# A change to a kernel

A Trainium2 kernel in raw Bass. Each change is traced through the code before it is run; then its result is given, and at the end why.

## The inputs

From the reference program:

~~~python
D_MODEL = 1024
BATCH = 1
SEQ = 512
DEPTH = 2
DEC_BATCH = 8
DEC_SEQ = 8
PAST_LEN = 4096
PAGE_SIZE = 128
EPS = 1e-6
NEG_BIG = -1e30
D_PLE = 256
GROUP_WIDTH = D_MODEL // 4
A_HEADS = 4
A_DK = GROUP_WIDTH // A_HEADS
A_DV = GROUP_WIDTH // A_HEADS
A_WIDTH = A_HEADS * A_DV
A_CHUNK = 16
B_HEADS = 4
B_DK = GROUP_WIDTH // B_HEADS
B_DV = GROUP_WIDTH // B_HEADS
B_WIDTH = B_HEADS * B_DV
B_QKV = 2 * B_HEADS * B_DK + B_WIDTH
B_CONV = 4
B_CHUNK = 64
C_WIDTH = GROUP_WIDTH
C_CONV = 31
D_GROUPS = 4
D_WIDTH = GROUP_WIDTH
D_GC = D_WIDTH // D_GROUPS
POOL_WINDOWS = (2, 4, 8, 16)
POOL_BUF = 15
MIX_WIDTH = A_WIDTH + B_WIDTH + C_WIDTH + D_WIDTH
IN_SIZES = (A_HEADS * A_DK, A_HEADS * A_DK, A_WIDTH, A_WIDTH, B_QKV, B_WIDTH, B_HEADS, B_HEADS, 2 * C_WIDTH, D_WIDTH)
IN_COLS = 2 * A_HEADS * A_DK + 2 * A_WIDTH + B_QKV + B_WIDTH + 2 * B_HEADS + 2 * C_WIDTH + D_WIDTH
PEER_HEADS = 8
PEER_NKEYS = 128
PEER_N = PEER_NKEYS * PEER_NKEYS
PEER_DKEY = 128
PEER_TOPK = 16
~~~

The reference program's inputs, by name, type and shape:

~~~text
x_prompt: float32 [1, 512, 1024]
x_sample: float32 [8, 8, 1024]
state_hgrn: float32 [2, 8, 4, 64, 64]
state_gdn: float32 [2, 8, 4, 64, 64]
state_gdn_conv: float32 [2, 8, 3, 768]
state_conf_conv: float32 [2, 8, 30, 256]
state_pool: float32 [2, 8, 15, 256]
p_prompt: float32 [2, 1, 512, 256]
p_sample: float32 [2, 8, 8, 256]
norm_mix: float32 [2, 1024]
w_in: float32 [2, 1024, 2824]
hgrn_lb_logits: float32 [2, 256]
hgrn_norm: float32 [2, 256]
gdn_conv_w: float32 [2, 4, 768]
gdn_a_log: float32 [2, 4]
gdn_dt_bias: float32 [2, 4]
gdn_norm: float32 [2, 64]
conf_dw_w: float32 [2, 31, 256]
conf_dw_b: float32 [2, 256]
conf_ln_g: float32 [2, 256]
conf_ln_b: float32 [2, 256]
pool_w: float32 [2, 4, 64, 64]
pool_scale: float32 [2, 256]
w_out: float32 [2, 1024, 1024]
norm_ffn: float32 [2, 1024]
peer_wq: float32 [2, 1024, 1024]
peer_keys: float32 [2, 8, 2, 128, 64]
peer_u: float32 [2, 16384, 1024]
peer_v: float32 [2, 16384, 1024]
norm_ple: float32 [2, 1024]
ple_gate_w: float32 [2, 1024, 1024]
ple_proj_w: float32 [2, 256, 1024]
norm_final: float32 [1024]
~~~

## The kernel

This version passes the check below. Parts that the changes do not touch are left out, as marked.

~~~python
from contextlib import ExitStack
import numpy as np
import concourse.bass as bass
from concourse import mybir
F32 = mybir.dt.float32
F32R = mybir.dt.float32r
U32 = mybir.dt.uint32
ALU = mybir.AluOpType
ACT = mybir.ActivationFunctionType
AX = mybir.AxisListType.X
D = 1024
KT = D // 128
# ... lines 13 to 23 left out
NT = len(ROWS)
# ... lines 25 to 108 left out
    put["halves"] = s // 64 == t // 64
    tok = np.arange(TOK)
    put["carry"] = np.broadcast_to(np.where(tok < SEQ, tok % 128 != 0, tok % NS != 0), (128, TOK))
    put["iota"] = np.broadcast_to(t, (128, 128))
    windows = np.stack([np.where(t < 64, 2, 4), np.where(t < 64, 8, 16)], 1)
    put["inv_count"] = (1.0 / np.minimum(windows[:, :, None], np.arange(16) + 1)).reshape(128, 32)
    put["inv_window"] = 1.0 / windows
    put["eps"] = np.full((128, 1), EPS)
    put["sample_col"] = np.where(s < SAM, SEQ - DENSE0 + s, COL[SPLIT] - DENSE0 + s)
    put["gather_row"] = s * NKEYS * NKEYS
    at, parts, n = {}, [], 0
    for name, a in put.items():
        a = np.asarray(a, np.float32)
        at[name] = (n, a.shape[1])
        parts.append(a)
        n += a.shape[1]
    return at, np.ascontiguousarray(np.concatenate(parts, 1))
PARAMS = [("gain", 24), ("hnorm", 2), ("gnorm", 1), ("qconv", 24), ("cconv", 62), ("cbias", 2), ("cgain", 2),
          ("cshift", 2), ("pscale", 2), ("poolw", 128), ("alog", 4), ("dt", 4), ("logits", 4)]
PARW = sum(w for _, w in PARAMS)
class Counts:
    def __init__(self, known):
        self.known, self.now, self.marks = known, {}, {}
    def up(self, name, by, label):
        self.now[name] = self.now.get(name, 0) + by
        if label:
            assert label not in self.marks, label
            self.marks[label] = (name, self.now[name])
    def same(self, label, as_label):
        self.marks[label] = self.marks[as_label]
class Engine:
    def __init__(self, eng, name, counts):
        self.eng, self.name, self.counts, self.waited = eng, name, counts, {}
    def wait_ge(self, sem, value):
        if value > self.waited.get(id(sem), 0):
            self.waited[id(sem)] = value
            self.eng.wait_ge(sem, value)
    def did(self, ins, *label):
        self.counts.up(self.name, 1, label)
    def sent(self, name, ins, *label):
        self.counts.up(name, 16, label)
def trunk(nc, din, dout, gates_dram, gelus_dram, known):
    natural_dram = gelus_dram.rearrange("e n t -> (e n t)")[0:128 * NKEYS * NKEYS].rearrange("(p e) -> p e", p=128)
    dense_dram = nc.dram_tensor("dense_gelus", (NKEYS, NKEYS, DW), F32, kind="Internal").ap()
    gates_rows = gates_dram.rearrange("b r c t -> (b r c t)").rearrange("(g p b i t) -> g p b i t", g=NKEYS // GROUP, p=128, b=NBLK, i=GROUP)
    ctx = ExitStack()
    counts = Counts(known and known["marks"])
    sems = {}
    def sem(name):
        if name not in sems:
            sems[name] = ctx.enter_context(nc.semaphore(name))
        return sems[name]
    def at(*label):
        return 1 if known is None else known["marks"][label][1]
    def made(*label):
        return (sem("pe_done"), 1) if known is None else (sem(known["marks"][label][0]), at(*label))
    def count(name):
        return counts.now.get(name, 0)
    CAT, _ = constants()
    CONSTW = sum(w for _, w in CAT.values())
    place = {}
    def memory(scope, name, size, kind=F32):
        place.update(tensor=scope.enter_context(nc.sbuf_tensor(name, [128, size], kind)), at=0, size=size)
    PS = ctx.enter_context(nc.psum_tensor("banks", [128, 8, 512], F32))
    def region(*shape):
        n = int(np.prod(shape))
        a = place["tensor"][:, place["at"]:place["at"] + n]
        place["at"] += n
        assert place["at"] <= place["size"], (place["at"], place["size"])
        if len(shape) == 2:
            return a.rearrange("p (a b) -> p a b", a=shape[0])
        if len(shape) == 3:
            return a.rearrange("p (a b c) -> p a b c", a=shape[0], b=shape[1])
# ... lines 182 to 193 stand in the diff
    place["at"] = 0
    GSM = region(512)
    SST = region(4, SAM)
    HS = region(2, NB, 64)
    phase_x = ExitStack()
    memory(phase_x, "x", KT * TOK)
    XT = region(KT, TOK)
    place["at"] = 0
    GS = region(2, NB, 64)
    QKN = region(2, 8, 64)
    QDN = region(2, 4, 64)
    QKT = region(2, 4, 128)
    LB = region(2, 4, 128)
    place["at"] = 2 * NB * 64
    SQX = region(4, TOK)
    assert place["at"] <= KT * TOK - 2 * 4 * 128
    place["at"] = 0
    OH1 = region(2, 8, 128)
    OH2 = region(2, 8, 128)
    place["at"] = 0
    UA = region(4, D)
    phase = ExitStack()
    memory(phase, "mixers", MIXW)
    MIXT = region(KT, TOK)
    WFbase = place["at"]
    WF = region(NWF, D)
    WT = region(KT, TMW)
    Wbase = place["at"]
    ZQ = region(2, TOK)
    KF = region(2, TOK)
    LA = region(2, TOK)
    KD = region(2, TOK)
    LF = region(2, TOK)
    EL = region(2, TOK)
    GA = region(2, TOK)
    place["at"] = Wbase + KT * D
    GB = region(2, TOK)
    QR_AT = place["at"]
    QR = region(6, QW + NB * QWS)
    VT = region(NT, 256)
    BA = region(NT, 8)
    TMP = place["at"]
    CU = region(2, CW + NB * CWS)
    CS = region(2, TOK)
    CY = region(2, TOK)
    CQ = region(2, TOK)
# ... lines 240 to 245 stand in the diff
    QP = region(2, 2, TOK)
    HSP = region(5, 2, 128)
    KDT = region(2, 256)
    place["at"] = TMP + 7767
    ST = region(4, 4, 128)
    XC = region(6, TOK)
    place["at"] = TMP + 2560
    VM = region(4, NB, 64)
    place["at"] = WFbase
    DQ = region(NT, 4, 128)
    RH1 = region(NT, 4, 64)
    RH2 = region(NT, 4, 64)
    KDEC = region(NT, 4, 64)
    QDT = region(NT, 2, 128)
    GSP = region(2, 2, 128)
    XI = region(NT, 4, 128)
    W2T = region(NT, 2, 128)
    UU = region(2, 4, 64)
    GSQ = region(2, 128)
    GRT = region(2, 128)
    GON = region(2, 128)
    place["at"] = TMP + TMPW - KT * D
    WO = region(KT, D)
    place["at"] = TMP
    DA = region(NT, 4, 128)
    TI = region(NT, 4, 128)
    PI = region(RING, 4, 128)
    UM = region(4, NB, 64)
    UT = region(2, 128)
    place["at"] = TMP + 9815
    AM = region(RING, 4, 128)
    place["at"] = QR_AT
    HO = region(NT, 2, 128)
    HSQ = region(NT, 2, 128)
    HRT = region(2, 128)
    HON = region(2, 128)
    assert place["at"] <= QR_AT + 6 * (QW + NB * QWS)
    phase.close()
    phase = ExitStack()
    part = ExitStack()
    memory(part, "peer_scores", UNION)
    QT = region(HEADS, TOK)
    WQ = region(NWF, D)
    KEYS = region(HEADS, NKEYS)
    SCO = region(2, 2048)
    SV = region(256)
    SI = region(256).bitcast(U32)
    SIF = region(256)
    CAND = region(2048)
    CV = region(128)
    CI = region(128).bitcast(U32)
    CI2 = region(2, 128).bitcast(U32)
    CIF = region(2, 128)
    PICK = CAND
    IGT = region(3, 128)
    GSUM = region(16)
    part.close()
    memory(phase, "peer_gates", UNION)
    place["at"] = HEADS * TOK
    UC = region(2, D)
    place["at"] = 0
    GBUF = region(2, NKEYS, GBLK)
    place["at"] = UNION - 5 * D
    PICKSUM = region(D)
    GU = region(4, D)
    assert UNION - 5 * D >= 2 * NKEYS * GBLK
    memory(phase, "peer_x_parts", 2 * KT * TOK, F32R)
    XR = region(2, KT, TOK)
    memory(phase, "u_parts", 4 * D, F32R)
    UR = region(2, 2, D)
    stage_size = 4 * D + 2 * DW + 2 * 256 + 3 * PW3 + 4 * SLOTS + 4 * GSLOTS
    memory(phase, "u_stage", stage_size)
# ... lines 318 to 334 left out
    memory(phase, "ple_gap", UNION)
    SG = region(2, D)
    TP = region(2, D)
    memory(phase, "ple", KT * D + 2 * D + 2 * TOK + D)
# ... lines 339 to 345 left out
    memory(phase, "gated_parts", NVB * 2 * PW3, F32R)
    HR = region(NVB, 2, PW3)
    memory(phase, "gated", NVB * PW3)
    GE = region(NVB, PW3)
    memory(phase, "v_parts", NVB * 2 * D, F32R)
    VR = region(NVB, 2, D)
    memory(phase, "v_stage", NVB * D)
# ... lines 353 to 358 left out
    memory(phase, "high_n", 2 * D, F32R)
    HIGH_N = region(2, D)
    memory(phase, "parts_a", KT * TOK, F32R)
    PARTS_A = region(4, D)
    memory(phase, "high_c", UNION, F32R)
    place["at"] = HEADS * TOK
    HIGH_C = region(2, D)
    memory(phase, "x_parts_gap", 2 * KT * TOK)
    memory(phase, "u_raw", 4 * D)
    RAW_U = region(2, 2, D)
    memory(phase, "low_s", stage_size, F32R)
# ... lines 370 to 409 left out
    pe_done, act_done, dve_done, pool_done = sem("pe_done"), sem("act_done"), sem("dve_done"), sem("pool_done")
# ... lines 411 to 500 left out
    block = ctx.enter_context(nc.Block())
# ... lines 502 to 522 left out
        for L in range(DEPTH):
# ... lines 524 to 699 left out
        for L in range(DEPTH):
# ... lines 701 to 1283 left out
                turn(3 * L + 3, 2)
            ple_half(SAMPLE, 1)
            if L + 1 < DEPTH:
                turn(3 * L + 3, 3)
    @block.scalar
    def _(eng):
        act = Engine(eng, "act_done", counts)
        A = eng.activation
        def rms(u, i):
            R = ROWS[i]
            act.wait_ge(*(made("h", u, i) if u else made("x", i)))
            if i >= 2:
                if u == 3 * DEPTH:
                    act.wait_ge(*made("y_out", i - 2))
                else:
                    act.wait_ge(pe_done, at("filled", "xt", u, i - 2, 1))
            elif u and u % 3 == 0:
                act.wait_ge(pe_done, at("filled", "xt", u - 1, SAMPLE if i == 0 else 3, 1))
            act.did(A(XN[0:R, i % 2, :], H[0:R, i, :], ACT.Square, accum_out=SS[0:R, i:i + 1]).then_inc(act_done, 1))
            act.wait_ge(act_done, count("act_done"))
            act.did(A(SS[0:R, 5 + i:6 + i], SS[0:R, i:i + 1], ACT.Sqrt, scale=1.0 / D, bias=const("eps")[0:R]).then_inc(act_done, 1), "rms", u, i)
        def copy_out(label, dst, src_part, func=ACT.Copy, **kw):
            act.wait_ge(pe_done, at("filled", *label))
            b = bank(*label)
            act.did(A(dst, src_part(b), func, **kw).then_inc(act_done, 1), "drained", *label)
        def head_squares(L, i):
            R = ROWS[i]
            act.wait_ge(pe_done, at("filled", "ho", L, i))
            act.wait_ge(sem("qkv_stored"), at("qkv_out", L, 5))
            b = bank("ho", L, i).rearrange("p (c r) -> p c r", c=4)
            act.did(A(HO[:, i, :, 0:R], b[:, 0:2, 0:R], ACT.Copy).then_inc(act_done, 1))
            act.did(A(HSQ[:, i, :, 0:R], b[:, 0:2, 0:R], ACT.Square).then_inc(act_done, 1), "drained", "ho", L, i)
            counts.same(("h_sq", L, i), ("drained", "ho", L, i))
        def head_roots(L, i):
            R = ROWS[i]
            act.wait_ge(pe_done, at("filled", "h_ms", L, i))
            b = bank("h_ms", L, i).rearrange("p (c r) -> p c r", c=4)
            if i:
                act.wait_ge(dve_done, at("ha", L, i - 1))
            act.did(A(HRT[:, :, 0:R], b[:, 0:2, 0:R], ACT.Sqrt, scale=1.0 / 64, bias=const("eps")).then_inc(act_done, 1), "drained", "h_ms", L, i)
        def take(L, j):
            name = FM[j]
            c = int(name[-1])
            kind = name[:-1]
            if kind == "ca":
                return
            for part in "ps":
                label = ("z", L, j, part)
                act.wait_ge(pe_done, at("filled", *label))
                b = bank(*label)
                src = b[:, 0:HALF]
                pick = lambda t: t[:, c, 0:HALF] if part == "p" else t[:, c, HALF:TOK]
                if kind == "cb":
                    act.did(A(pick(CS), src, ACT.Sigmoid).then_inc(act_done, 1), "drained", *label)
                elif kind == "p":
                    for dst, piece, _, last in padded_parts(part, PX, c, PW, POOLB, PWS, b):
                        act.did(A(dst, piece, ACT.Copy).then_inc(act_done, 1), *(("drained",) + label if last else ()))
                elif kind == "k":
                    for dst, piece, _, last in padded_parts(part, QR, c, QW, BCONV - 1, QWS, b):
                        act.did(A(dst, piece, ACT.Copy).then_inc(act_done, 1), *(("drained",) + label if last else ()))
                elif kind == "f":
                    act.did(A(pick(LF), src, ACT.Sigmoid).then_inc(act_done, 1))
                    act.did(A(pick(KF), src, ACT.Sigmoid, scale=-1.0).then_inc(act_done, 1), "drained", *label)
                elif kind == "ga":
                    act.did(A(pick(GA), src, ACT.Sigmoid).then_inc(act_done, 1), "drained", *label)
                elif kind == "q":
                    act.did(A(pick(ZQ), src, ACT.Silu).then_inc(act_done, 1), "drained", *label)
                elif kind == "gb":
                    act.did(A(pick(GB), src, ACT.Silu).then_inc(act_done, 1), "drained", *label)
        act.wait_ge(sem("const_loaded"), at("consts"))
        for L in range(DEPTH):
            if L == 0:
                for i in range(NT):
# ... lines 1357 to 1363 stand in the diff
                R = ROWS[i]
                act.wait_ge(pe_done, at("filled", "zt", L, i))
                b = bank("zt", L, i)
                act.did(A(VT[0:R, i, :], b[0:R, 0:256], ACT.Copy).then_inc(act_done, 1))
                act.did(A(BA[0:R, i, :], b[0:R, 256:264], ACT.Copy).then_inc(act_done, 1), "drained", "zt", L, i)
            counts.same(("vt", L), ("drained", "zt", L, NT - 1))
            act.wait_ge(dve_done, at("hf", L))
            act.did(A(LF[:, :, :], LF[:, :, :], ACT.Ln).then_inc(act_done, 1), "hlog", L)
            act.did(A(GSM[:, 40:44], par("alog"), ACT.Exp).then_inc(act_done, 1), "ealog", L)
            act.wait_ge(dve_done, at("dtx", L))
            act.did(A(GSM[:, 20:40], GSM[:, 20:40], ACT.Exp).then_inc(act_done, 1), "dte", L)
            take(L, FM_FIRST)
            act.wait_ge(dve_done, at("cyc", L))
            act.did(A(CQ[:, :, :], CY[:, :, :], ACT.Square).then_inc(act_done, 1), "cvar_in", L)
            for c in range(2):
                for part, c0, c1 in (("p", 0, SEQ), ("s", SEQ, TOK)):
                    act.wait_ge(pe_done, at("filled", "py", L, c, part))
                    b = bank("py", L, c, part)
                    act.did(A(MIXT[:, 6 + c, c0:c1], b[:, 0:c1 - c0], ACT.Copy, scale=par("pscale")[:, c:c + 1]).then_inc(act_done, 1), "drained", "py", L, c, part)
            counts.same(("pout", L), ("drained", "py", L, 1, "s"))
            take(L, FM_FIRST + 1)
            act.wait_ge(dve_done, at("hla", L))
            act.did(A(EL[:, :, :], LA[:, :, :], ACT.Exp).then_inc(act_done, 1), "hel", L)
            act.wait_ge(dve_done, at("hdl", L))
            act.did(A(KD[:, :, :], KD[:, :, :], ACT.Exp).then_inc(act_done, 1), "hkde", L)
            for part, c0, c1 in (("p", 0, SEQ), ("s", SEQ, TOK)):
                act.wait_ge(pe_done, at("filled", "cvar", L, part))
                b = bank("cvar", L, part)
                act.did(A(CQ[:, 0, c0:c1], b[:, 0:c1 - c0], ACT.Sqrt, scale=1.0 / 256, bias=const("eps")).then_inc(act_done, 1), "drained", "cvar", L, part)
            act.wait_ge(dve_done, at("cyn", L))
            for c in range(2):
                act.did(A(MIXT[:, 4 + c, :], CY[:, c, :], ACT.Silu, scale=par("cgain")[:, c:c + 1],
                          bias=par("cshift")[:, c:c + 1]).then_inc(act_done, 1), *(("cout", L) if c == 1 else ()))
            act.wait_ge(dve_done, at("dte1", L))
            act.did(A(GSM[:, 20:40], GSM[:, 20:40], ACT.Ln).then_inc(act_done, 1), "dtl", L)
            act.did(A(GSM[:, BETA:BETA + 20].rearrange("p (i h) -> p i h", i=NT), BA[:, :, 0:4], ACT.Sigmoid).then_inc(act_done, 1), "beta", L)
            act.wait_ge(pool_done, at("q_zero", L))
            for c in range(2):
                for hh in range(2):
                    r = slice(64 * hh, 64 * hh + 64)
                    act.did(A(QP[r, c, hh, :], ZQ[r, c, :], ACT.Copy).then_inc(act_done, 1), *(("q_plain", L, c) if hh else ()))
            def unit_exp(u):
                l, c, T = unit_of(u)
                act.wait_ge(dve_done, at("e_in", L, u))
                v = halves(EE[:, u % 2], l, T)
                act.did(A(v[:, :, 0, :], v[:, :, 0, :], ACT.Exp, scale=-1.0).then_inc(act_done, 1))
                act.did(A(v[:, :, 1, :], v[:, :, 1, :], ACT.Exp).then_inc(act_done, 1), "e", L, u)
            def turned_out(i):
                R = ROWS[i]
                act.wait_ge(pe_done, at("filled", "kdt", L, i))
                b = bank("kdt", L, i)
                if i >= 2:
                    act.wait_ge(pe_done, at("filled", "hu", L, i - 2))
                act.did(A(KDT[0:R, i % 2, :], b[0:R, 0:256], ACT.Copy).then_inc(act_done, 1), "drained", "kdt", L, i)
            take(L, FM_FIRST + 2)
            for p in range(HUNITS // 2):
                if FM_FIRST + 3 + p < NFM:
                    take(L, FM_FIRST + 3 + p)
                if p < HUNITS // 2 - 1:
                    unit_exp(2 * p + 2)
                    unit_exp(2 * p + 3)
                if p == 0:
                    act.wait_ge(dve_done, at("betac", L))
                    act.did(A(GSM[:, LNB:LNB + 20], GSM[:, LNB:LNB + 20], ACT.Ln).then_inc(act_done, 1), "lnb", L)
            for c in range(6):
                act.wait_ge(dve_done, at("qr_ready", L, c))
                act.did(A(XC[:, c, :], XC[:, c, :], ACT.Silu).then_inc(act_done, 1), *(("xc", L) if c == 5 else ()))
            act.wait_ge(pe_done, at("w_in", L))
            act.wait_ge(act_done, at("xc", L))
            act.did(A(SQX, XC[:, 0:4, :], ACT.Square).then_inc(act_done, 1), "sqx", L)
            turned_out(0)
            turned_out(1)
            act.wait_ge(pe_done, at("filled", "ss", L))
# ... lines 1437 to 1441 left out
            for R, c0, c1 in tiles_columns(0, 4):
                act.did(A(GSM[0:R, EG + c0:EG + c1], b[0:R, c0:c1], ACT.Exp).then_inc(act_done, 1), *(("eg", L) if c0 else ()))
            act.did(A(GSM[:, TOTP:TOTP + 24], b[:, 64:88], ACT.Exp).then_inc(act_done, 1), "tot", L)
            act.wait_ge(dve_done, at("gdl", L))
            for R, c0, c1 in tiles_columns(EKD, 4):
                act.did(A(GSM[0:R, c0:c1], GSM[0:R, c0:c1], ACT.Exp).then_inc(act_done, 1), *(("ekd", L) if c0 > EKD else ()))
# ... lines 1448 to 1452 left out
            def decays(i):
                R = ROWS[i]
                act.wait_ge(dve_done, at("da_in", L, i))
                for h in range(4):
                    act.did(A(DA[0:R, i, h, 0:R], DA[0:R, i, h, 0:R], ACT.Exp, bias=GSM[0:R, GPB + 4 * i + h:GPB + 4 * i + h + 1]).then_inc(act_done, 1), *(("da", L, i) if h == 3 else ()))
                act.wait_ge(dve_done, at("drained", "gb", L, i))
                for h in range(4):
                    act.did(A(DQ[0:R, i, h, 0:R], DQ[0:R, i, h, 0:R], ACT.Exp, bias=GSM[0:R, NEG_G + 4 * i + h:NEG_G + 4 * i + h + 1]).then_inc(act_done, 1), *(("dq", L, i) if h == 3 else ()))
# ... lines 1461 to 1632 left out
            for pos, i in enumerate(TILES):
                for p in range(first, first + A_PAIRS[pos]):
                    if p == EXP_AT[pos]:
                        act.wait_ge(dve_done, at("gsub", L, i))
                        g = IGT[:, 2, 0:64] if i == SPLIT else IGT[:, 2, :]
                        act.did(A(g, g, ACT.Exp).then_inc(act_done, 1), "gexp", L, i)
# ... lines 1639 to 1713 left out
    def _(eng):
        pool = Engine(eng, "pool_done", counts)
        for L in range(DEPTH):
# ... lines 1717 to 1779 left out
            def low_u(n):
                pool.wait_ge(u_hi, LOADS * L + n + 1)
                raw, high, low = u_place(n)
                eng.tensor_tensor(low, raw, high.bitcast(F32), ALU.subtract).then_inc(u_low, 1)
# ... lines 1784 to 1810 left out
            pool.wait_ge(oh_ready, UNITS * L + 1)
            if L:
                pool.wait_ge(row_used, ALL_SLOTS * L)
            for g in range(STEPS):
                if g < 3:
                    for m in range(LEAD // 3 * g, LEAD // 3 * (g + 1)):
                        gather_natural(m)
                for m in slots_of_step(g + 1):
                    gather_row(m)
                    gather_natural(m + LEAD)
            for s in range(4):
                gather_row(GSLOTS + s)
            for i in range(2):
                pool.wait_ge(d_gelu[i], 16 * (NKEYS // 2) * (L + 1))
            for s in range(WEIGHTS_AHEAD):
                gather_weight(s)
            for s in range(4, SLOTS):
                gather_row(GSLOTS + s)
                gather_weight(s - 4 + WEIGHTS_AHEAD)
    @block.vector
    def _(eng):
        dve = Engine(eng, "dve_done", counts)
        TT, TS, STT = eng.tensor_tensor, eng.tensor_scalar, eng.scalar_tensor_tensor
        def scale(u, i):
            R = ROWS[i]
            dve.wait_ge(act_done, at("rms", u, i))
            dve.did(eng.reciprocal(SS[0:R, 10 + i:11 + i], SS[0:R, 5 + i:6 + i]).then_inc(dve_done, 1))
            dve.wait_ge(dve_done, count("dve_done"))
            dve.did(TS(XN[0:R, i % 2, :], H[0:R, i, :], SS[0:R, 10 + i:11 + i], None, ALU.mult).then_inc(dve_done, 1), "xn", u, i)
        def turned(u, i):
            R = ROWS[i]
            gain = par("gain")[:, (u % 3) * 8:(u % 3) * 8 + 8]
            for half in range(2):
                dve.wait_ge(pe_done, at("filled", "xt", u, i, half))
                b = bank("xt", u, i, half).rearrange("p (k r) -> p k r", k=4)
                dve.did(TT(XT[:, 4 * half:4 * half + 4, COL[i]:COL[i] + R], b[:, :, 0:R],
                           bc(gain[:, 4 * half:4 * half + 4], 2, R), ALU.mult).then_inc(dve_done, 1), "drained", "xt", u, i, half)
        def head_out(L, i, kind, RT, ON, gate, w, k0):
            R = ROWS[i]
            cols = slice(COL[i], COL[i] + R)
            dve.wait_ge(act_done, at("drained", kind + "_ms", L, i))
            dve.did(eng.reciprocal(RT[:, :, 0:R], RT[:, :, 0:R]).then_inc(dve_done, 1))
            dve.wait_ge(dve_done, count("dve_done"))
            if kind == "h":
                dve.wait_ge(act_done, at("drained", "ho", L, i))
                dve.did(TT(ON[:, :, 0:R], HO[:, i, :, 0:R], RT[:, :, 0:R], ALU.mult).then_inc(dve_done, 1))
            else:
                dve.wait_ge(pe_done, at("filled", "go", L, i))
                b = bank("go", L, i).rearrange("p (c r) -> p c r", c=4)
                dve.did(TT(ON[:, :, 0:R], b[:, 0:2, 0:R], RT[:, :, 0:R], ALU.mult).then_inc(dve_done, 1), "drained", "go", L, i)
            dve.wait_ge(dve_done, count("dve_done"))
            for c in range(2):
                dve.did(STT(MIXT[:, k0 + c, cols], ON[:, c, 0:R], w[:, c:c + 1], gate[:, c, cols], ALU.mult, ALU.mult).then_inc(dve_done, 1), *((kind + "a", L, i) if c == 1 else ()))
        def add_h(L, i, half, label, u):
            R = ROWS[i]
            dve.wait_ge(pe_done, at("filled", label, L, i, half))
            b = bank(label, L, i, half)
            hs = H[0:R, i, half * 512:(half + 1) * 512]
            dve.did(TT(hs, hs, b[0:R, :], ALU.add).then_inc(dve_done, 1), "drained", label, L, i, half)
            if half == 1:
                counts.same(("h", u, i), ("drained", label, L, i, half))
        dve.wait_ge(sem("const_loaded"), at("consts"))
        dve.wait_ge(sem("params_loaded"), at("params", 0))
        lg = par("logits")
        for L in range(DEPTH):
            if L == 0:
                for i in range(NT):
                    scale(0, i)
                    if i:
                        turned(0, i - 1)
            turned(3 * L, NT - 1)
            if L == 0:
                dve.did(eng.memset(LBV[:, 0:2], 0.0).then_inc(dve_done, 1))
# ... lines 1884 to 1899 stand in the diff
            for c in range(2):
                ja, jb = FM.index(f"ca{c}"), FM.index(f"cb{c}")
                for part in "ps":
                    dve.wait_ge(act_done, at("drained", "z", L, jb, part))
                    dve.wait_ge(pe_done, at("filled", "z", L, ja, part))
                    b = bank("z", L, ja, part)
                    for dst, piece, cols, last in padded_parts(part, CU, c, CW, CCONV - 1, CWS, b):
                        gate = CS[:, c, cols] if cols.stop <= SEQ else sam(CS, c)
                        dve.did(TT(dst, piece, gate, ALU.mult).then_inc(dve_done, 1), *(("drained", "z", L, ja, part) if last else ()))
                counts.same(("cu_ready", L, c), ("drained", "z", L, ja, "s"))
            for c in range(2):
                dve.wait_ge(sem(f"cu{c}_loaded"), at("cu", L, c))
            dve.wait_ge(dve_done, count("dve_done"))
            for j in range(CCONV):
                for c in range(2):
                    w = par("cconv")[:, c * CCONV + j:c * CCONV + j + 1]
                    for out, src in ((CY[:, c, 0:SEQ], CU[:, c, j:j + SEQ]),
                                     (sam(CY, c), CU[:, c, CW:].rearrange("p (b w) -> p b w", b=NB)[:, :, j:j + NS])):
                        if j == 0:
                            dve.did(TS(out, src, w, par("cbias")[:, c:c + 1], ALU.mult, ALU.add).then_inc(dve_done, 1))
                        else:
                            dve.did(STT(out, src, w, out, ALU.mult, ALU.add).then_inc(dve_done, 1), *(("cmean_in", L) if (j, c) == (CCONV - 1, 1) and out.shape[-1] == NS else ()))
                dve.wait_ge(dve_done, count("dve_done"))
            for c in range(2):
                for part in "ps":
                    dve.wait_ge(act_done, at("drained", "z", L, FM.index(f"p{c}"), part))
                dve.wait_ge(sem(f"px{c}_loaded"), at("px", L, c))
            PXS = lambda t, a, b, r=slice(0, 128), c=slice(0, 2): t[r, c, a:b]
            PSS = lambda t, c, a, b, r=slice(0, 128): t[r, c, PW:].rearrange("p (b w) -> p b w", b=NB)[:, :, a:b]
            steps = [(PX, PA, 1), (PA, PB, 2), (PB, PA, 4), (PA, PB, 8)]
            for n, (src, dst, by) in enumerate(steps):
                lo = 2 * by - 1
                for c in range(2):
                    if n >= 2 and c == 0:
                        continue
                    dve.did(TT(dst[:, c, lo:PW], src[:, c, lo:PW], src[:, c, lo - by:PW - by], ALU.add).then_inc(dve_done, 1))
                    dve.did(TT(PSS(dst, c, lo, PWS), PSS(src, c, lo, PWS), PSS(src, c, lo - by, PWS - by), ALU.add).then_inc(dve_done, 1))
                dve.wait_ge(dve_done, count("dve_done"))
                c, r = n // 2, slice(64 * (n % 2), 64 * (n % 2) + 64)
                ic = const("inv_count")[r, 16 * c:16 * c + 16]
                iw = const("inv_window")[r, c:c + 1]
                dve.did(TT(CS[r, c, 0:16], dst[r, c, POOLB:POOLB + 16], ic, ALU.mult).then_inc(dve_done, 1))
                dve.wait_ge(dve_done, count("dve_done"))
                dve.did(TT(CS[r, c, 0:16], CS[r, c, 0:16], PX[r, c, POOLB:POOLB + 16], ALU.subtract).then_inc(dve_done, 1))
                dve.did(STT(CS[r, c, 16:SEQ], dst[r, c, POOLB + 16:PW], iw, PX[r, c, POOLB + 16:PW],
                            ALU.mult, ALU.subtract).then_inc(dve_done, 1))
                dve.did(STT(CS[r, c, SEQ:TOK].rearrange("p (b w) -> p b w", b=NB), PSS(dst, c, POOLB, PWS, r), iw,
                            PSS(PX, c, POOLB, PWS, r), ALU.mult, ALU.subtract).then_inc(dve_done, 1), *(("pdiff", L) if n == 3 else ()))
            for c in range(2):
                counts.same(("px_ready", L, c), ("pdiff", L))
            for name in ("f0", "f1"):
                for part in "ps":
                    dve.wait_ge(act_done, at("drained", "z", L, FM.index(name), part))
            for c in range(2):
                dve.did(TS(LF[:, c, :], LF[:, c, :], LBV[:, 2 + c:3 + c], LBV[:, c:c + 1], ALU.mult, ALU.add).then_inc(dve_done, 1))
                dve.did(TS(KF[:, c, :], KF[:, c, :], LBV[:, 2 + c:3 + c], None, ALU.mult).then_inc(dve_done, 1), *(("hk", L) if c else ()))
            dve.wait_ge(dve_done, count("dve_done"))
            dve.did(TS(LF[:, :, :], LF[:, :, :], F_MIN, None, ALU.max).then_inc(dve_done, 1), "hf", L)
            x = GSM[:, 0:20].rearrange("p (i h) -> p i h", i=NT)
            dve.wait_ge(act_done, at("vt", L))
            dve.did(TT(x, BA[:, :, 4:8], bc(par("dt"), 1, NT), ALU.add).then_inc(dve_done, 1))
            dve.wait_ge(dve_done, count("dve_done"))
            dve.did(TS(GSM[:, 20:40], GSM[:, 0:20], -1.0, None, ALU.mult).then_inc(dve_done, 1))
            dve.wait_ge(dve_done, count("dve_done"))
            dve.did(TT(GSM[:, 20:40], GSM[:, 20:40], GSM[:, 0:20], ALU.min).then_inc(dve_done, 1), "dtx", L)
            dve.wait_ge(act_done, at("hlog", L))
            for c in range(2):
                dve.did(eng.tensor_tensor_scan(LA[:, c, :], const("carry"), LF[:, c, :], 0.0, ALU.mult, ALU.add).then_inc(dve_done, 1), *(("hla", L) if c else ()))
            dve.wait_ge(dve_done, count("dve_done"))
            for c in range(2):
                for c0, c1, n in ((0, SEQ, NT - 1), (SEQ, TOK, NB)):
                    la = LA[:, c, c0:c1].rearrange("p (n t) -> p n t", n=n)
                    w = (c1 - c0) // n
                    dve.did(TT(KD[:, c, c0:c1].rearrange("p (n t) -> p n t", n=n),
                               la[:, :, w - 1:w].broadcast_to([128, n, w]), la, ALU.subtract).then_inc(dve_done, 1), *(("hdl", L) if (c, c0) == (1, SEQ) else ()))
            for part, c0, c1 in (("p", 0, SEQ), ("s", SEQ, TOK)):
                dve.wait_ge(pe_done, at("filled", "cmean", L, part))
                b = bank("cmean", L, part)
                for c in range(2):
                    ins = STT(CY[:, c, c0:c1], b[:, 0:c1 - c0], -1.0 / 256, CY[:, c, c0:c1], ALU.mult, ALU.add)
# ... lines 1980 to 1982 left out
            dve.did(TS(GSM[:, 20:40], GSM[:, 20:40], 1.0, None, ALU.add).then_inc(dve_done, 1), "dte1", L)
# ... lines 1984 to 1992 left out
            dve.did(eng.reciprocal(CQ[:, 1, :], CQ[:, 0, :]).then_inc(dve_done, 1))
# ... lines 1994 to 1996 left out
            dve.did(STT(GSM[:, 0:20], GSM[:, 0:20], 0.0, GSM[:, 20:40], ALU.max, ALU.add).then_inc(dve_done, 1))
# ... lines 1998 to 2010 left out
            def decay_steps(u):
# ... lines 2012 to 2019 left out
                dve.did(TT(EE[:, u % 2, 0:T].rearrange("p (n t) -> p n t", t=w), la,
                           la[:, :, w // 2 - 1:w // 2].broadcast_to([128, T // w, w]), ALU.subtract).then_inc(dve_done, 1), "e_in", L, u)
# ... lines 2022 to 2049 left out
            def conv(c):
# ... lines 2051 to 2053 left out
                for j in range(BCONV):
# ... lines 2055 to 2057 left out
                    for out, src in ((XC[:, c, 0:SEQ], QR[:, c, j:j + SEQ]),
# ... lines 2059 to 2061 left out
                        else:
                            ins = STT(out, src, w, out, ALU.mult, ALU.add)
                        dve.did(ins.then_inc(dve_done, 1), *(("qr_ready", L, c) if j == BCONV - 1 and out.shape[-1] == NS else ()))
            def step_state(i):
# ... lines 2066 to 2068 left out
                for c in range(2):
                    for hh in range(2):
                        r = slice(64 * hh, 64 * hh + 64)
                        dve.did(STT(HSP[r, i + 1, c, r], HSP[r, i, c, r], EL[r, c, last:last + 1],
                                    b[r, c * 128 + 64 * hh:c * 128 + 64 * hh + 64], ALU.mult, ALU.add).then_inc(dve_done, 1),
# ... lines 2074 to 2088 left out
            def sample_state():
                dve.wait_ge(pe_done, at("filled", "ho", L, SAMPLE))
                for cc in range(2):
# ... lines 2092 to 2096 left out
                    dve.did(TT(HS[:, cc], HS[:, cc], b, ALU.add).then_inc(dve_done, 1), "drained", "hu", L, SAMPLE, cc)
# ... lines 2098 to 2107 left out
            for R, c0, c1 in tiles_columns(0, 4):
                dve.did(TT(GSM[0:R, EKD + c0:EKD + c1], b[0:R, 20 + c0:20 + c1], GSM[0:R, NEG_G + c0:NEG_G + c1], ALU.add).then_inc(dve_done, 1), *(("gdl", L) if c0 else ()))
            dve.wait_ge(act_done, at("lnb", L))
            for R, c0, c1 in tiles_columns(0, 4):
                dve.did(TT(GSM[0:R, GPB + c0:GPB + c1], b[0:R, c0:c1], GSM[0:R, LNB + c0:LNB + c1], ALU.add).then_inc(dve_done, 1), *(("drained", "gg", L) if c0 else ()))
# ... lines 2113 to 2116 left out
            for R, c0, c1 in tiles_columns(0, 8):
                dve.did(eng.reciprocal(GSM[0:R, QKI + c0:QKI + c1], GSM[0:R, QKR + c0:QKR + c1]).then_inc(dve_done, 1))
# ... lines 2119 to 2126 left out
            def turned_rows(i):
# ... lines 2128 to 2137 left out
                dve.did(STT(DA[0:R, i, :, 0:R], b[0:R, :, 0:R], -1.0, bc(const("below" + suf)[0:R, 0:R], 1, 4), ALU.mult, ALU.add).then_inc(dve_done, 1), "da_in", L, i)
                dve.did(TT(DQ[0:R, i, :, 0:R], b[0:R, :, 0:R], bc(const("upto" + suf)[0:R, 0:R], 1, 4), ALU.add).then_inc(dve_done, 1), "drained", "gb", L, i)
# ... lines 2140 to 2161 left out
            def sample_step(l):
# ... lines 2163 to 2170 left out
                if l == 6:
                    dve.wait_ge(pe_done, at("filled", "go", L, i))
                    for c in range(2):
# ... lines 2174 to 2177 left out
                        dve.did(TT(GS[:, c], GS[:, c], b.rearrange("p (b v) -> p b v", b=NB), ALU.add).then_inc(dve_done, 1), "drained", "gs", L, i, c)
                    counts.same(("gs_sample", L), ("drained", "gs", L, i, 1))
                    head_out(L, i, "g", GRT, GON, GB, par("gnorm").broadcast_to([128, 2]), 2)
            for l in range(7):
                for i in LEVEL_TILES[l]:
# ... lines 2183 to 2185 left out
                    if l == 0:
                        eye = bc(ident[0:R, 0:R], 1, 4)
                        dve.wait_ge(pool_done, at("am", L, i, 0))
                        dve.did(TT(t_next, eye, AM[0:R, LEVEL_AT[0, i] % RING, :, 0:R], ALU.subtract).then_inc(dve_done, 1), "ti", L, i, 1)
                        dve.wait_ge(pe_done, at("filled", "pi", L, i, 0))
                        b = bank("pi", L, i, 0).rearrange("p (h t) -> p h t", h=4)
                        dve.did(TT(x_next, eye, b[0:R, :, 0:R], ALU.subtract).then_inc(dve_done, 1), "drained", "pi", L, i, 0)
# ... lines 2193 to 2196 left out
                    dve.did(TT(x_next, x_next, b[0:R, :, 0:R], ALU.subtract).then_inc(dve_done, 1), "drained", "dx", L, i, l)
# ... lines 2198 to 2202 left out
            for i in range(SAMPLE):
# ... lines 2204 to 2211 left out
                for c in range(2):
                    for hh in range(2):
                        r = slice(64 * hh, 64 * hh + 64)
                        dve.did(STT(GSP[r, (i + 1) % 2, c, r], GSP[r, i % 2, c, r], GSM[r, TOTP + 4 * c + i:TOTP + 4 * c + i + 1],
                                    b[r, c * 128 + 64 * hh:c * 128 + 64 * hh + 64], ALU.mult, ALU.add).then_inc(dve_done, 1),
# ... lines 2217 to 2223 left out
            def wq_low(j):
                dve.wait_ge(act_done, at("wq_high", L, j))
                dve.did(TT(UR[:, j % 2, 1, :], WQ[:, j % NWF, :], UR[:, j % 2, 0, :].bitcast(F32), ALU.subtract).then_inc(dve_done, 1),
                        "wq_low", L, j)
            def xr_low(i):
                cols = slice(COL[i], COL[i] + ROWS[i])
                dve.wait_ge(act_done, at("xr_high", L, i))
                dve.did(TT(XR[:, 1, :, cols], XT[:, :, cols], XR[:, 0, :, cols].bitcast(F32), ALU.subtract).then_inc(dve_done, 1),
# ... lines 2232 to 2251 left out
            for pos, i in enumerate(TILES):
# ... lines 2253 to 2276 left out
                dve.did(TT(sums, bc(two[:, :, 0, :], 3, TOPK), bc(two[:, :, 1, :], 2, TOPK), ALU.add).then_inc(dve_done, 1))
# ... lines 2278 to 2301 left out
                dve.did(TT(g3, cv, cv[:, :, 0:1].broadcast_to([128, H_, TOPK]), ALU.subtract).then_inc(dve_done, 1), "gsub", L, i)
# ... lines 2303 to 2306 left out
                for q in range(2):
# ... lines 2308 to 2312 left out
                    dve.did(eng.tensor_reduce(IGT[:, q, 0:N_], flat, AX, ALU.add).then_inc(dve_done, 1))
                    dve.wait_ge(dve_done, count("dve_done"))
                dve.wait_ge(act_done, at("gexp", L, i))
                dve.did(eng.tensor_reduce(GSUM[:, 0:H_], g3, AX, ALU.add).then_inc(dve_done, 1))
                dve.wait_ge(dve_done, count("dve_done"))
                dve.did(eng.reciprocal(GSUM[:, 8:8 + H_], GSUM[:, 0:H_]).then_inc(dve_done, 1))
                dve.wait_ge(dve_done, count("dve_done"))
                if i == SAMPLE:
                    dve.did(TT(GATE.rearrange("p (h k) -> p h k", h=H_), g3, bc(GSUM[:, 8:8 + H_], 2, TOPK), ALU.mult).then_inc(dve_done, 1))
                    dve.did(STT(DOT, IGT[:, 0, 0:N_], float(NKEYS), IGT[:, 1, 0:N_], ALU.mult, ALU.add).then_inc(dve_done, 1))
                    dve.wait_ge(dve_done, count("dve_done"))
                    dve.did(TS(IDX[:, 0, :], DOT, float(DW), const("sample_col"), ALU.mult, ALU.add).then_inc(dve_done, 1))
                    dve.did(TS(IDX[:, 1, :], DOT, float(NKEYS * NKEYS * L), None, ALU.add).then_inc(dve_done, 1), "idx", L)
                    dve.wait_ge(dve_done, count("dve_done"))
                elif i == GATHER:
                    dve.did(TT(GATEG.rearrange("p (h k) -> p h k", h=H_), g3, bc(GSUM[:, 8:8 + H_], 2, TOPK), ALU.mult).then_inc(dve_done, 1))
                    dve.did(STT(WGTG, IGT[:, 0, :], float(NKEYS), IGT[:, 1, :], ALU.mult, ALU.add).then_inc(dve_done, 1))
                    dve.wait_ge(dve_done, count("dve_done"))
                    dve.did(TS(IDXG[:, 0, :], WGTG, const("gather_row"), None, ALU.add).then_inc(dve_done, 1))
                    dve.did(TS(IDXG[:, 1, :], WGTG, float(NKEYS * NKEYS * L), None, ALU.add).then_inc(dve_done, 1), "idxg", L)
# ... lines 2333 to 2351 left out
            def low_u(q):
                dve.wait_ge(u_hi, LOADS * L + NKEYS + q + 1)
                raw, high, low = u_place(NKEYS + q)
                TT(low, raw, high.bitcast(F32), ALU.subtract).then_inc(u_low_dve, 1)
            def add_natural(m):
# ... lines 2357 to 2365 left out
                else:
                    ins = STT(XN[:, 0, :], GU[:, m % 4, :], w, XN[:, 0, :], ALU.mult, ALU.add)
                ins.then_inc(row_used, 1)
            def add_picked(m):
# ... lines 2370 to 2379 left out
                else:
                    ins = STT(PICKSUM, GU[:, t % 4, :], w, PICKSUM, ALU.mult, ALU.add)
# ... lines 2382 to 2393 left out
            for j in range(NKEYS):
# ... lines 2395 to 2402 left out
                TT(VR[:, s, 1, :], VS[:, s, :], VR[:, s, 0, :].bitcast(F32), ALU.subtract).then_inc(v_low, 1)
                if j == WEIGHED - 1:
                    dve.wait_ge(row_used, ALL_SLOTS * L + GSLOTS)
                    dve.did(TT(H[:, GATHER, :], H[:, GATHER, :], XN[:, 0, :], ALU.add).then_inc(dve_done, 1), "h", 3 * L + 2, GATHER)
# ... lines 2407 to 2410 left out
                TT(HR[:, s, 1, :], GE[:, s, :], HR[:, s, 0, :].bitcast(F32), ALU.subtract).then_inc(h_low, 1)
                if j == TURN_ROW - 4:
                    scale(3 * L + 2, GATHER)
            def add_down(i):
                w = ACROSS[i]
                for half in range(2):
# ... lines 2417 to 2419 left out
                    dve.did(TT(hs, hs, b[0:w, :], ALU.add).then_inc(dve_done, 1), "drained", "vo", L, i, half)
                counts.same(("h", 3 * L + 2, i), ("drained", "vo", L, i, 1))
            def picked_done():
                dve.wait_ge(row_used, ALL_SLOTS * (L + 1))
                dve.did(TT(H[0:SAM, SAMPLE, :], H[0:SAM, SAMPLE, :], PICKSUM[0:SAM], ALU.add).then_inc(dve_done, 1), "h", 3 * L + 2, SAMPLE)
                dve.did(TT(H[64:128, SPLIT, :], H[64:128, SPLIT, :], PICKSUM[64:128], ALU.add).then_inc(dve_done, 1), "picked", L)
# ... lines 2426 to 2430 left out
            def ple_half(i, half):
# ... lines 2432 to 2438 left out
                dve.did(TT(H[0:R, i, hs], H[0:R, i, hs], TP[0:R, i % 2, hs], ALU.add).then_inc(dve_done, 1), *(("h", 3 * L + 3, i) if half else ()))
            def next_scale(i):
# ... lines 2441 to 2446 left out
                dve.did(eng.reciprocal(SS[0:R, 10 + i:11 + i], SS[0:R, 5 + i:6 + i]).then_inc(dve_done, 1))
# ... lines 2448 to 2487 left out
    ctx.close()
# ... lines 2489 to 2563 left out
~~~

## The check

Each version is built for the chip and then run in the instruction-level simulator with its race detector on. The run must end, and the outputs must be finite and agree with the reference within bounds. A version can fail by a data race, a semaphore race, a deadlock, NaN or inf, wrong values, a read of memory that it has not written, or a refusal by the build. The simulator fills memory that was never written with NaN and refuses most reads of bytes that still belong to an earlier tile. The race detector takes semaphore waits and drains, with what follows from them, as order. Queue order serves between TensorE's matmuls and transposes, except in the row-tile case below; on another engine it does not order a compute instruction's write after an earlier compute instruction's read, whatever the distance. It also counts as data races, when nothing orders them, two engines on one PSUM bank and 32-partition quadrant, reads included; two matmuls from different row tiles of one tiling mode into one bank and quadrant; and two Pool instructions in which different Q7 cores both read or both write the same 16 partitions, the cores being counted from each operand's start partition. A wait on an engine's compute instruction covers its earlier compute instructions. Most reads of SBUF or PSUM bytes last written under another tensor's name are refused, padding included.

## Change 1, to the kernel above

~~~diff
--- before.py
+++ after.py
@@ -182,12 +182,12 @@
         if len(shape) == 4:
             return a.rearrange("p (a b c d) -> p a b c d", a=shape[0], b=shape[1], c=shape[2])
         return a
-    memory(ctx, "kept", NT * D + CONSTW + PARW + 16 + 12)
+    memory(ctx, "kept", NT * D + CONSTW + PARW + 16 + 4)
     H = region(NT, D)
     CONST = region(CONSTW)
     PAR = region(PARW)
     SS = region(16)
-    LBV = region(12)
+    LBV = region(4)
     phase_n = ExitStack()
     memory(phase_n, "normed", 2 * D)
     XN = region(2, D)
@@ -240,6 +240,7 @@
     PX = region(2, PW + NB * PWS)
     PA = region(2, PW + NB * PWS)
     PB = region(2, PW + NB * PWS)
+    LBT = PA[:, 0, 0:8]
     place["at"] = TMP
     KLOW = region(2, TOK)
     EE = region(2, TOK)
@@ -1357,7 +1358,7 @@
                     rms(0, i)
             if L:
                 act.wait_ge(dve_done, at("lbx", L))
-                act.did(A(LBV[:, 6:10], LBV[:, 6:10], ACT.Exp).then_inc(act_done, 1), "lbe", L)
+                act.did(A(LBT[:, 2:6], LBT[:, 2:6], ACT.Exp).then_inc(act_done, 1), "lbe", L)
             for j in range(FM_FIRST):
                 take(L, j)
             for i in range(NT):
@@ -1884,16 +1885,16 @@
                 dve.wait_ge(dve_done, count("dve_done"))
                 dve.did(TS(LBV[:, 2:4], LBV[:, 0:2], -1.0, 1.0, ALU.mult, ALU.add).then_inc(dve_done, 1), "lb", L)
             else:
-                dve.did(TT(LBV[:, 4:6], lg[:, 0:2], lg[:, 2:4], ALU.max).then_inc(dve_done, 1))
+                dve.did(TT(LBT[:, 0:2], lg[:, 0:2], lg[:, 2:4], ALU.max).then_inc(dve_done, 1))
                 dve.wait_ge(dve_done, count("dve_done"))
-                dve.did(TT(LBV[:, 6:8], lg[:, 0:2], LBV[:, 4:6], ALU.subtract).then_inc(dve_done, 1))
-                dve.did(TT(LBV[:, 8:10], lg[:, 2:4], LBV[:, 4:6], ALU.subtract).then_inc(dve_done, 1), "lbx", L)
+                dve.did(TT(LBT[:, 2:4], lg[:, 0:2], LBT[:, 0:2], ALU.subtract).then_inc(dve_done, 1))
+                dve.did(TT(LBT[:, 4:6], lg[:, 2:4], LBT[:, 0:2], ALU.subtract).then_inc(dve_done, 1), "lbx", L)
                 dve.wait_ge(act_done, at("lbe", L))
-                dve.did(TT(LBV[:, 4:6], LBV[:, 6:8], LBV[:, 8:10], ALU.add).then_inc(dve_done, 1))
+                dve.did(TT(LBT[:, 0:2], LBT[:, 2:4], LBT[:, 4:6], ALU.add).then_inc(dve_done, 1))
                 dve.wait_ge(dve_done, count("dve_done"))
-                dve.did(eng.reciprocal(LBV[:, 10:12], LBV[:, 4:6]).then_inc(dve_done, 1))
+                dve.did(eng.reciprocal(LBT[:, 6:8], LBT[:, 0:2]).then_inc(dve_done, 1))
                 dve.wait_ge(dve_done, count("dve_done"))
-                dve.did(TT(LBV[:, 0:2], LBV[:, 8:10], LBV[:, 10:12], ALU.mult).then_inc(dve_done, 1))
+                dve.did(TT(LBV[:, 0:2], LBT[:, 4:6], LBT[:, 6:8], ALU.mult).then_inc(dve_done, 1))
                 dve.wait_ge(dve_done, count("dve_done"))
                 dve.did(TS(LBV[:, 2:4], LBV[:, 0:2], -1.0, 1.0, ALU.mult, ALU.add).then_inc(dve_done, 1), "lb", L)
             dve.wait_ge(pool_done, at("halos", L))
~~~

### Trace

1. The diff, hunk by hunk.
 - "kept" shrinks from `... + 16 + 12` to `... + 16 + 4`, and `LBV = region(12)` becomes `region(4)`.
 - `LBT = PA[:, 0, 0:8]` names the first eight words of `PA`, channel 0, in "mixers".
 - ScalarE's `Exp` in layer 1 moves from `LBV[:, 6:10]` to `LBT[:, 2:6]`.
 - VectorE's else branch moves its temporaries: LBV 4:6 to LBT 0:2, 6:8 to 2:4, 8:10 to 4:6, 10:12 to 6:8. The result stays in LBV 0:2 and 2:4. No semaphore, wait or label changes.

2. Space and bounds. The regions of "kept" need NT*D + CONSTW + PARW + 16 + 4, exactly the new size, so `assert place["at"] <= place["size"]` holds with equality. The tensor is 32 bytes per partition smaller. `PA = region(2, PW + NB * PWS)` is a 3-D view; `[:, 0, 0:8]` gives [128, 8] with unit step. Its largest slice is 6:8, inside eight. The assignment precedes `place["at"] = TMP` and leaves the cursor alone.

3. Is anything above LBV column 3 still used? Layer 0 writes `LBV[:, 0:2]` and `LBV[:, 2:4]`. The use is `TS(LF[:, c, :], LF[:, c, :], LBV[:, 2 + c:3 + c], LBV[:, c:c + 1], ...)` and the `KF` line with `2 + c:3 + c`; for c = 0 and 1 that is columns 0 to 3. All printed uses of 4 to 11 were renamed.

4. Operand rules. Each instruction runs on partitions 0 to 127 in SBUF, F32, two columns wide (four for the Exp). `LBT[:, 2:4]` with `LBT[:, 4:6]` are two SBUF inputs starting at partition 0, the same quadrant. F32 offsets are element-aligned, as the Trainium skill's SBUF page asks. Nothing here is illegal.

5. Who writes LBT under the name "mixers" before each read, at L = 1?
 - The max writes 0:2 from `par("logits")`; the wait on `count("dve_done")` follows.
 - The two subtracts write 2:4 and 4:6, reading 0:2. The second carries "lbx".
 - ScalarE waits "lbx", then reads and writes 2:6: all four columns were written. It signals "lbe".
 - VectorE waits "lbe", adds 2:4 and 4:6 into 0:2. Wait, then reciprocal 0:2 into 6:8. Wait, then 4:6 times 6:8 into LBV 0:2. Wait, then LBV 2:4.
 No column is read before being written. The arithmetic is the old one: exp(second) over the sum of both.

6. Order among these instructions. The sum overwrites LBT 0:2, which both subtracts read. Queue order would not suffice on VectorE. `dve.wait_ge(act_done, at("lbe", L))` does: the Exp came after "lbx", and that increment covers both subtracts. ScalarE's in-place write of 2:6 comes after the subtract writes by the same "lbx" wait.

7. Does the first LBT write collide with what layer 0 left in these bytes? In layer 0 the address served `PA`, then possibly other overlays of "mixers", then peer or PLE tensors at the same addresses. Before the branch stands `turned(3 * L, NT - 1)`, with `dve.wait_ge(pe_done, at("filled", "xt", u, i, half))` for u = 3, i = 4. That transpose takes the last normalised tile, which needs `scale`, which needs `rms`, whose wait is `made("h", 3, 4)`; that label is set in `ple_half` after half 1, when PLE of that tile is over. So the write lies behind the last tile's "h" and everything that fed it: VectorE's peer work, TensorE's matmuls, ScalarE's copies, the gathers summed in `picked_done`. Earlier VectorE accesses are covered by the increment of that last `xn`. The producer side of `turn` is left out, so the PE's own wait cannot be quoted.

8. Could a DMA or Pool instruction still use the bytes then? `h` of the sample tile includes `wait_ge(row_used, ALL_SLOTS * (L + 1))`, so all gathered rows were used; the gathers themselves sit after Pool's `d_gelu` waits. A store out of the peer stage is therefore old. Weight loads for layer 1 go to lines left out; the printed weight regions `WF` and `WT` lie before `Wbase`, below TMP, and `WO` is a separate overlay ending at `TMP + TMPW`. A load into PA's bytes this early would also have to live through the pool steps that rewrite PA. No printed line makes one.

9. Pool's halos are the one unseen neighbour. The old first write of PA came after `dve.wait_ge(pool_done, at("halos", L))`; LBT comes before it. Do halos touch PA columns 0 to 7? The padding that the steps need is in their source `PX`. For n = 0, lo = 1 and PA 1:PW is written; for n = 1, lo = 3 and by = 2, so PA is read from 1. For n = 3, by = 8, lo = 15: PA is read from 7, after n = 2 wrote from 7. PA column 0 is never read, so PA needs no zeroing. The Pool lines are left out, but nothing printed requires a write there.

10. Can ScalarE or another overlay touch the bytes between the first LBT write and the last LBT read? ScalarE runs `take` only after its own Exp, and its targets are CS, PX, QR, LF, KF, GA, ZQ, GB; those are regions placed together with PA and do not overlap it. `KLOW`, `EE`, `QP`, `HSP`, `ST` overlays belong to the later head work, after "pdiff" has used PA and PB. Loads named cu and px target CU and PX.

11. When PA is taken back: n = 0 writes `dst[:, c, lo:PW]`, PA columns 1 and up, while LBT 4:8 was read by the multiply. After the multiply stands `dve.wait_ge(dve_done, count("dve_done"))`, and again before and within the convolution. The write is ordered. LBV itself remains until LF and KF use it, and is outside the overlay, so the pool steps do not damage the result.

12. Weighing. No wait moved, so no new cycle appears. Values are the same, every column is written before its read, and the space fits. The riskiest access is the first LBT write at L = 1, into bytes that layer 0's later tensors shared and ahead of the halos wait; the "filled xt" wait in `turned(3 * L, NT - 1)` closes the layer 0 side. The unseen Pool and DMA lines leave a small chance of a data race. A pass is expected.

Verdict before the run: it passes the check (chance of passing: 86 in 100).

### Result

The version passed the check. It also gave the right result on a Trainium2 chip.

## Why change 1 passed

A near version was refused by the build:

~~~text
AssertionError: ran out of SBUF while allocating tensor u_stage (dt.float32[128, 7488]); need 29952B, have 29920B (base=199424, top=229344)
  line 2553, in kernel: known = trunk(scratch, *declared(scratch, shapes), None)
  line 317, in trunk: memory(phase, "u_stage", stage_size)
  line 171, in memory: place.update(tensor=scope.enter_context(nc.sbuf_tensor(name, [128, size], kind)), at=0, size=size)
~~~

From that version to this one:

~~~diff
--- before.py
+++ after.py
@@ -183,10 +183,10 @@
             return a.rearrange("p (a b c d) -> p a b c d", a=shape[0], b=shape[1], c=shape[2])
         return a
-    memory(ctx, "kept", NT * D + CONSTW + PARW + 16 + 12 + 8)
+    memory(ctx, "kept", NT * D + CONSTW + PARW + 16 + 4)
     H = region(NT, D)
     CONST = region(CONSTW)
     PAR = region(PARW)
     SS = region(16)
-    LBV = region(12)
+    LBV = region(4)
     phase_n = ExitStack()
     memory(phase_n, "normed", 2 * D)
@@ -241,4 +241,5 @@
     PA = region(2, PW + NB * PWS)
     PB = region(2, PW + NB * PWS)
+    LBT = PA[:, 0, 0:8]
     place["at"] = TMP
     KLOW = region(2, TOK)
@@ -1358,5 +1359,5 @@
             if L:
                 act.wait_ge(dve_done, at("lbx", L))
-                act.did(A(LBV[:, 6:10], LBV[:, 6:10], ACT.Exp).then_inc(act_done, 1), "lbe", L)
+                act.did(A(LBT[:, 2:6], LBT[:, 2:6], ACT.Exp).then_inc(act_done, 1), "lbe", L)
             for j in range(FM_FIRST):
                 take(L, j)
@@ -1885,14 +1886,14 @@
                 dve.did(TS(LBV[:, 2:4], LBV[:, 0:2], -1.0, 1.0, ALU.mult, ALU.add).then_inc(dve_done, 1), "lb", L)
             else:
-                dve.did(TT(LBV[:, 4:6], lg[:, 0:2], lg[:, 2:4], ALU.max).then_inc(dve_done, 1))
+                dve.did(TT(LBT[:, 0:2], lg[:, 0:2], lg[:, 2:4], ALU.max).then_inc(dve_done, 1))
                 dve.wait_ge(dve_done, count("dve_done"))
-                dve.did(TT(LBV[:, 6:8], lg[:, 0:2], LBV[:, 4:6], ALU.subtract).then_inc(dve_done, 1))
-                dve.did(TT(LBV[:, 8:10], lg[:, 2:4], LBV[:, 4:6], ALU.subtract).then_inc(dve_done, 1), "lbx", L)
+                dve.did(TT(LBT[:, 2:4], lg[:, 0:2], LBT[:, 0:2], ALU.subtract).then_inc(dve_done, 1))
+                dve.did(TT(LBT[:, 4:6], lg[:, 2:4], LBT[:, 0:2], ALU.subtract).then_inc(dve_done, 1), "lbx", L)
                 dve.wait_ge(act_done, at("lbe", L))
-                dve.did(TT(LBV[:, 4:6], LBV[:, 6:8], LBV[:, 8:10], ALU.add).then_inc(dve_done, 1))
+                dve.did(TT(LBT[:, 0:2], LBT[:, 2:4], LBT[:, 4:6], ALU.add).then_inc(dve_done, 1))
                 dve.wait_ge(dve_done, count("dve_done"))
-                dve.did(eng.reciprocal(LBV[:, 10:12], LBV[:, 4:6]).then_inc(dve_done, 1))
+                dve.did(eng.reciprocal(LBT[:, 6:8], LBT[:, 0:2]).then_inc(dve_done, 1))
                 dve.wait_ge(dve_done, count("dve_done"))
-                dve.did(TT(LBV[:, 0:2], LBV[:, 8:10], LBV[:, 10:12], ALU.mult).then_inc(dve_done, 1))
+                dve.did(TT(LBV[:, 0:2], LBT[:, 4:6], LBT[:, 6:8], ALU.mult).then_inc(dve_done, 1))
                 dve.wait_ge(dve_done, count("dve_done"))
                 dve.did(TS(LBV[:, 2:4], LBV[:, 0:2], -1.0, 1.0, ALU.mult, ALU.add).then_inc(dve_done, 1), "lb", L)
~~~

The easiest place to break was the first `LBT` write at L = 1. It lands in `PA`'s bytes, which other tensors overlay, and now precedes `dve.wait_ge(pool_done, at("halos", L))`. What precedes it is `turned(3 * L, NT - 1)` with `dve.wait_ge(pe_done, at("filled", "xt", u, i, half))`, which places layer 0's tile work before it. Afterwards "lbx" and "lbe" order the two engines, and the `count("dve_done")` waits order VectorE with itself until the multiply puts the result in `LBV`. The pool steps rewrite `PA` only after that. `LBV` lies outside the overlay.

The deciding rule for the near version is the allocator's, from its message: `need 29952B, have 29920B`, 32 bytes per partition short. Its "kept" held `16 + 12 + 8` words; this version's holds `16 + 4`, 16 words or 64 bytes less. By that arithmetic this version has 29,984 bytes and 32 spare. The kernel before the change, with `16 + 12`, would have had 29,952, an exact fit, which agrees with its passing. Shrinking `LBV` to four words while the temporaries sit in `PA` is what leaves that room. The passing check and the right result on the chip cover this version only; the near version was not run.

The trace in hindsight. Step 7 decided it, with 5, 6 and 11 for order afterwards. Step 8 has one false detail: "the gathers themselves sit after Pool's `d_gelu` waits". The Pool loop issues `gather_row(m)`, `gather_natural(m)` and the first four `gather_row(GSLOTS + s)` before those waits; only `gather_weight` and the later rows follow. The `row_used` wait that step also names still orders the used rows. Step 2 gave the direction, 32 bytes less, without forming the total; the message supplies it.

Step 7's chain through `scale` rests on left-out lines, since the printed call with u = 0 stands under `if L == 0` and `next_scale` is cut. Steps 8 to 10 lean on unseen Pool and DMA lines. The pass settles those doubts for the check.

To carry over. When small temporaries move from a kept tensor into an overlaid one, check which wait retires the old users of those bytes before the first new write, and which wait retires the last new read before the overlay's own first write. When SBUF is nearly full, count the kept words in bytes too: here 32 bytes decided the build.
